# Two-layer hybrid diffusion transformer with RWKV, convolution, pooling and Fourier mixers

A Trainium2 kernel in Tile, and a series of changes to it. Each change is traced through the code, then its result is given.

The kernel runs two layers over an image segment of 1024 tokens and a context segment of 256, with activations split into high and low float32r parts for the TensorE products. In `rwkv2` ten pairs of 128-token blocks pass through generators (`prep`, `inner`, `front_b`, `finish`) which `_Weave` advances one yield per `W.step()`, 14 steps per iteration, and `chain`, which advances at every second step, while a filler generator emits the other mixers' work between them. Long-lived SBUF tiles come from rings made by `rg`, which reuse the same tiles in turn, and small triangular blocks are re-laid out through DRAM tiles such as `Ad` and `Td`. The order in which the generators emit instructions is the program order; the framework derives every read-after-write, write-after-read and write-after-write wait from it and grants slots at first writes.

## The inputs

The reference program's inputs, by name, type and shape:

~~~text
x: float32 [1, 1024, 1024]
c: float32 [1, 1024]
ctx: float32 [1, 256, 1024]
c_ctx: float32 [1024]
w_mod: float32 [2, 1024, 6144]
b_mod: float32 [2, 6144]
norm1_g: float32 [2, 1024]
norm2_g: float32 [2, 1024]
w_in: float32 [2, 1024, 2176]
w_out: float32 [2, 1024, 1024]
rwkv_mu_prev: float32 [2, 1152]
rwkv_mu_next: float32 [2, 1152]
rwkv_w0: float32 [2, 2, 256]
rwkv_w2: float32 [2, 2, 64, 256]
rwkv_a0: float32 [2, 2, 256]
rwkv_a2: float32 [2, 2, 64, 256]
rwkv_g2: float32 [2, 128, 256]
rwkv_k_k: float32 [2, 256]
rwkv_k_a: float32 [2, 256]
rwkv_r_k: float32 [2, 4, 64]
rwkv_gn_w: float32 [2, 256]
rwkv_gn_b: float32 [2, 256]
pool_w: float32 [2, 4, 64, 64]
pool_scale: float32 [2, 256]
fourier_w: float32 [2, 256, 256]
conv_dw_w: float32 [2, 31, 256]
conv_dw_b: float32 [2, 256]
conv_ln_g: float32 [2, 256]
conv_ln_b: float32 [2, 256]
conv_pw: float32 [2, 256, 256]
ffn_w_in: float32 [2, 1024, 5632]
ffn_w_out: float32 [2, 2816, 1024]
final_norm_g: float32 [1024]
~~~

## The kernel

This version passes the check below. Parts that the changes do not touch are left out, as marked.

~~~python
import math
from contextlib import contextmanager
import numpy as np
import concourse.bass as bass
from concourse import mybir
F32 = mybir.dt.float32
F32R = mybir.dt.float32r
AF = mybir.ActivationFunctionType
ALU = mybir.AluOpType
PSUM = bass.MemoryType.PSUM
DRAM = bass.MemoryType.DRAM
L = 2
D = 1024
T = 1024
TC = 256
NK = 8
NIN = 17
G = 256
NFF = 22
GRID_W = 64
TBS = [("x", 0, 512), ("x", 512, 512), ("c", 0, 256)]
EC = math.exp(-0.5)
PASS = 1e-3 / 2.4
GAPS = 14
MLAG = 3
CLAG = (4, 1, 2)
TAPS = 8
PREPG = 8
WRING = 3
F2 = 8
M2 = 4
T2 = 73
SPRI = 1000
OLAG = 4
SIDEP = 2
MODP = 2
MODPE = ((3, 0),)
MK = 7
FR = "c2"
FILL = ((2.6, 1.2, 0.9), (2.3, 1.0, 0.9))
LA = 2
NC = 14
ORD = (1, 0)
OFILL = (1.0, 0.3, 0.8, 1.0)
LOP = (0, 2, 4)
SPV = ("11", "T1", "T2")
FF2 = ((0, 4), (4, 8), (8, 12), (12, 16), (16, 18), (18, 22))
POOL_W = (2, 4, 8, 16)
CB_GL, CB_R, CB_K, CB_V, CB_W, CB_A, CB_POOL, CB_FOUR, CB_CA, CB_CB = 0, 1, 3, 5, 7, 8, 9, 11, 13, 15
PV = [("n1g", 8), ("n2g", 8), ("bmod", 48), ("mup", 9), ("mun", 9), ("w0", 4), ("a0", 4), ("kk", 2), ("ka", 2),
      ("rk", 2), ("gnw", 2), ("gnb", 2), ("psc", 2), ("dwb", 2), ("lng", 2), ("lnb", 2), ("dww", 62)]
PV_OFF, _o = {}, 0
for _n, _w in PV:
    PV_OFF[_n] = _o
    _o += _w
PV_N = _o
CV = [("ident", 128), ("ones", 128), ("blk", 128), ("hs", 512), ("mask", 128), ("c64", 128), ("s64", 128), ("pinv", 2),
# ... lines 58 to 62 left out
CV_N = _o
def tile_hybrid_dit(tc, I, out, dbg=None, nlayers=L):
    nc = tc.nc
    from contextlib import ExitStack
    es = ExitStack()
    with es:
        cpool = es.enter_context(tc.tile_pool(name="cpool", bufs=1))
        big = es.enter_context(tc.tile_pool(name="big", bufs=1))
        pps = es.enter_context(tc.tile_pool(name="pps", bufs=1, space=PSUM))
        dr = es.enter_context(tc.tile_pool(name="dr", bufs=1, space=DRAM))
        K = _Kernel(tc, nc, cpool, big, pps, dr, I, out, dbg)
        K.run(nlayers)
class _Kernel:
    NB = {"t2": T2, "f2": F2, "c2": 10, "cp": 2, "m2": M2, "ps": 2, "pb": 2, "pc": 2, "pf": 2}
    NG = 2
    def __init__(s, tc, nc, cpool, big, pps, dr, I, out, dbg):
        s.tc, s.nc, s.cpool, s.big, s.pps, s.dr, s.I, s.out, s.dbg = tc, nc, cpool, big, pps, dr, I, out, dbg
        s.n = s.ngp = s.ndense = 0
        s.lo_eng = nc.vector
    def nm(s, base):
        s.n += 1
        return f"{base}{s.n}"
    def t2(s, dt=F32, tag="t2"):
        return s.big.tile([128, 512], dt, tag=tag, name=s.nm(tag + "_"), bufs=s.NB[tag])
    def f2(s, dt=F32):
        return s.t2(dt, "f2")
    def g(s):
        return s.big.tile([128, 128], F32, tag="g", name=s.nm("g_"), bufs=s.NG)
    def gg(s):
        return s.big.tile([128, 256], F32, tag="gg", name=s.nm("gg_"), bufs=2)
    def ps(s, tag="ps"):
        return s.pps.tile([128, 512], F32, tag=tag, name=s.nm(tag + "_"), bufs=s.NB[tag])
    def gps(s):
        s.ngp += 1
        return s.ps(("ps", "pc", "pb")[s.ngp % 3])
    def rows(s, nrow, segs, tag="t2"):
        res = [[None, None, None] for _ in range(nrow)]
        for r in res:
# ... lines 101 to 119 left out
    def mm(s, o, l, r, start, stop):
        s.nc.tensor.matmul(o, l, r, start=start, stop=stop)
    @contextmanager
    def ahead(s, by):
        s.tc.cur_priority -= by
        yield
        s.tc.cur_priority += by
    def dump(s, name, ap, off=0):
        if s.dbg and name in s.dbg:
            w = ap.shape[-1]
            s.nc.sync.dma_start(s.dbg[name][:, off:off + w], ap)
    def lab(s, x):
        s.label = x
        if s.dbg is not None:
            s.dbg.setdefault("_labs", []).append((s.nc.cur_bb.bb.instructions[-1].name, x))
    def consts(s):
        nc = s.nc
        s.fg = s.cpool.tile([128, 8], F32, name="fg")
        s.cc = s.cpool.tile([128, 8, 2], F32, name="cc")
        nc.sync.dma_start(s.cc, s.I["cc"])
        s.sc = s.cpool.tile([128, 8, 2], F32, name="sc")
        nc.scalar.activation(s.sc, s.cc, AF.Silu)
        s.pv = [s.cpool.tile([128, PV_N], F32, name=f"pv{l}") for l in range(L)]
        cv = s.cpool.tile([128, CV_N], F32, name="cv")
# ... lines 144 to 148 left out
        s.mod = [s.cpool.tile([128, 2, 48], F32, name=f"mod{l}") for l in range(L)]
        s.dv = []
        for l in range(L):
            d = s.cpool.tile([128, 85], F32, name=f"dv{l}")
            t = s.cpool.tile([128, 9], F32, name=f"dvt{l}")
# ... lines 154 to 161 left out
        s.A = [s.cpool.tile([128, 2, 2, 8], F32, name=f"A{l}") for l in range(L)]
    def P(s, l, n, j=None):
        o = PV_OFF[n]
        w = dict(PV)[n]
        return s.pv[l][:, o:o + w] if j is None else s.pv[l][:, o + j:o + j + 1]
    def mod_tile(s, l, j, half, k, tag):
        w = s.t2(tag=tag if l or j > 1 or k < MK else "m2")
        s.nc.sync.dma_start(w, s.I["wmod"][l, 2 * j + half, k // 2][:, (k % 2) * 512:(k % 2 + 1) * 512])
        return w
# ... lines 171 to 198 left out
    def mod_sum(s, l, j, half, dve, lag=0, tag="t2", atag=None):
# ... lines 200 to 225 left out
        s.mod_done(l, j, half, pt, nt)
    def mod_step(s):
        s.nmod += 1
        if s.nmod % MODP == 0:
            for m in list(s.mods):
                x = next(m, 0)
                if x == 0:
                    s.mods.remove(m)
                elif x is None:
                    break
    def wsplit(s, raw, tag="f2", eng=None):
        hi, lo = [s.t2(F32R, tag)[:, :raw.shape[-1]] for _ in range(2)]
        s.split(raw, hi, lo, eng)
        return hi, lo
    def wload(s, src, lo=0, hi=1024, tag="f2", eng=None, rtag="m2"):
        r = []
        for o in range(lo, hi, 512):
# ... lines 243 to 247 left out
        return r
    def wload2(s, src, cb, f0):
        raw = s.t2(tag="m2")
        s.nc.sync.dma_start(raw.rearrange("p (c n) -> p c n", c=2),
                            src[cb:cb + 2, :, f0 * 128:f0 * 128 + 256].rearrange("c p n -> p c n"))
        hl = s.wsplit(raw)
        return [[tuple(x[:, (2 * c + i) * 128:(2 * c + i + 1) * 128] for x in hl) for i in range(2)] for c in range(2)]
    def gemm(s, ps, w, acts, n):
        last = len(acts) - 1
        for i, ((wh, wl), (ah, al)) in enumerate(zip(w, acts)):
            s.mm(ps[:, :n], wh, ah, i == 0, False)
            s.mm(ps[:, :n], wh, al, False, False)
            s.mm(ps[:, :n], wl, ah, False, i == last)
    def split(s, src, hi, lo, eng=None):
        s.nc.scalar.copy(hi, src)
        (eng or s.lo_eng).tensor_tensor(lo, src, hi.bitcast(F32), ALU.subtract)
    def rstd_g(s, parts, n, nch, epscol, heads, ptag, tiles):
        nc = s.nc
        w = n // 4
        lhs = s.C["blk"][:, 48:80] if heads else s.C["ones"][:, 0:32]
        if len(parts) > 2:
            ps = s.ps(ptag)
        for j, a in enumerate(parts):
            sq = tiles(j)
            nc.scalar.activation(sq[:, :n], a, AF.Square)
            if len(parts) > 2:
                for g in range(4):
                    s.mm(ps[32 * g:32 * g + 32, :w], lhs, sq[:, g * w:(g + 1) * w], j == 0, j == len(parts) - 1)
            elif j:
                nc.vector.tensor_tensor(acc[:, :n], acc[:, :n], sq[:, :n], ALU.add)
            else:
                acc = sq
        yield
        if len(parts) <= 2:
            ps = s.ps(ptag)
            for g in range(4):
                s.mm(ps[32 * g:32 * g + 32, :w], lhs, acc[:, g * w:(g + 1) * w], True, True)
        r = tiles(len(parts))
        nc.scalar.activation(r[:, :w], ps[:, :w], AF.Sqrt, bias=s.C["eps"][:, epscol:epscol + 1], scale=1.0 / nch)
        nc.vector.reciprocal(r[:, :w], r[:, :w])
        yield
        yield
        ps = s.ps(ptag)
        for g in range(4):
            s.mm(ps[:, g * w:(g + 1) * w], s.C["hs"][:, g * 128:(g + 1) * 128], r[:, :w], True, True)
        return ps[:, :n]
    def rstd(s, *a):
        g = s.rstd_g(*a)
        while True:
            try:
                next(g)
            except StopIteration as e:
                return e.value
    def norm_r(s, h, tb, tag="ps", sq="t2"):
        return s.rstd([h[k][tb] for k in range(NK)], TBS[tb][2], D, 0, False, tag, lambda j: s.t2(tag=sq))
    def norm_tb(s, l, ni, h, tb, act, r=None):
        if r is None:
            r = s.norm_r(h, tb)
        for _ in s.norm_g(l, ni, h, tb, act, r):
            pass
# ... lines 308 to 319 left out
    def shift(s, l, cb, u, o):
# ... lines 321 to 328 left out
        if u[0] is not None:
            nc.vector.scalar_tensor_tensor(o[1][:, 0:1], u[0][:, 511:512], mp, o[1][:, 0:1], ALU.mult, ALU.add)
            nc.vector.scalar_tensor_tensor(o[0][:, 511:512], u[1][:, 0:1], mn, o[0][:, 511:512], ALU.mult, ALU.add)
    def dense(s, l, cb, acts, segs, tag="pf"):
        w = s.wload(s.I["win"][l, cb])
        s.u = u = s.rows(1, segs)[0]
        for tb in range(3):
            if u[tb] is not None:
                yield from s.dense_tb(w, u, acts, tb, tag)
# ... lines 338 to 350 left out
    def first(s, l):
        F = _Rwkv()
        F.w = [s.wload(s.I["win"][l, cb], tag="t2" if l else "f2", rtag="m2" if l else FR) for cb in (CB_W, CB_A)]
        F.u = [s.rows(1, ("x", "c"))[0] for _ in range(2)]
        return F
    def first_tb(s, F, acts, tb):
        s.lab("first")
        for b in range(2):
            for _ in s.dense_tb(F.w[b], F.u[b], acts, tb, "pf"):
                pass
    def spill(s, rows, dst):
        for tb, (_, o, n) in enumerate(TBS):
            if rows[tb] is not None:
                s.nc.sync.dma_start(dst[:, 512 * tb:512 * tb + n], rows[tb])
    def conv1(s, l, R, acts, segs, tag):
        nc = s.nc
        R.hc = []
        for b in range(2):
# ... lines 369 to 372 left out
            for tb in range(3):
                if ua[tb] is not None:
                    nc.scalar.activation(s.u[tb], s.u[tb], AF.Tanh, scale=0.5)
                    nc.vector.scalar_tensor_tensor(ua[tb], s.u[tb], 1.0, ua[tb], ALU.add, ALU.mult)
            d = s.dr.tile([128, 1280], F32, name=s.nm("hc"))
            s.spill(ua, d)
            R.hc.append(d)
        R.conv1 = True
    def rest(s, l, R, acts, segs):
        nc = s.nc
        R.pu, R.eo = [], {}
        for b in range(2):
            s.lab("v")
            yield from s.dense(l, CB_V + b, acts, ("x", "c"))
            s.spill(s.shifted(l, CB_V + b, s.u, ("x", "c")), R.rows["v"][:, b, :])
        for b in range(2):
            s.lab("pool1")
            yield from s.dense(l, CB_POOL + b, acts, segs)
            d = s.dr.tile([128, 1280], F32, name=s.nm("pu"))
            s.spill(s.u, d)
            R.pu.append(d)
        R.pool1 = True
        for b in range(2):
            s.lab("four1")
            yield from s.dense(l, CB_FOUR + b, acts, segs)
            s.four1(R, b, s.u, segs)
        s.lab("gate")
        yield from s.dense(l, CB_GL, acts, R.segs_r)
        o = s.shifted(l, CB_GL, s.u, R.segs_r)
        for a in o:
            if a is not None:
                nc.scalar.activation(a, a, AF.Tanh, scale=0.5)
                nc.gpsimd.tensor_scalar(a, a, 0.5, 0.5, ALU.mult, ALU.add)
        s.spill(o, R.gl)
    BLOCKS = [("x", 0, 352), ("x", 352, 352), ("x", 704, 320), ("c", 0, 256)]
    def window(s, src, seg, o, m, halo, tag):
        n, base = (1024, 0) if seg == "x" else (256, 1024)
        w = s.t2(tag=tag)
        lo, hi = max(o - halo, 0), min(o + m + halo, n)
        a, b = lo - o + halo, hi - o + halo
        if a:
            s.nc.gpsimd.memset(w[:, 0:a], 0.0)
        if b < m + 2 * halo:
            s.nc.gpsimd.memset(w[:, b:m + 2 * halo], 0.0)
        s.nc.sync.dma_start(w[:, a:b], src[:, base + lo:base + hi])
        return w
    def conv2(s, l, R, segs, swB, ymix):
# ... lines 420 to 474 left out
    def ystore(s, k, o, y, ymix):
        s.nc.sync.dma_start(ymix[k][:, o:o + y.shape[-1]], y)
        s.dump(f"y{k}", y, o)
    def pool(s, l, R, segs, swA, ymix):
# ... lines 479 to 481 left out
        for b in range(2):
            for seg, o, m_ in s.BLOCKS:
# ... lines 484 to 487 left out
                W = m_ + 16
# ... lines 489 to 521 left out
    def four1(s, R, b, u, segs):
        nc = s.nc
        for seg in segs:
            H = 512 if seg == "x" else 128
            a0, a1 = (u[0], u[1]) if seg == "x" else (u[2][:, 0:128], u[2][:, 128:256])
            ev, od = s.t2()[:, :H], s.t2()[:, :H]
            nc.scalar.copy(ev[:, 0:1], a0[:, 0:1])
            nc.scalar.copy(od[:, 0:1], a1[:, 0:1])
            nc.vector.tensor_tensor(ev[:, 1:H], a0[:, 1:H], a1[:, H - 1:0:-1], ALU.add)
            nc.vector.tensor_tensor(od[:, 1:H], a0[:, 1:H], a1[:, H - 1:0:-1], ALU.subtract)
            R.eo[seg, b] = e = s.dr.tile([128, 2 * H], F32, name=s.nm("eo"))
            nc.sync.dma_start(e[:, 0:H], ev)
            nc.sync.dma_start(e[:, H:2 * H], od)
    def four2(s, R, segs, swB, ymix):
# ... lines 536 to 545 left out
        for seg in segs:
            s.lab("four2")
            n = 1024 if seg == "x" else 256
            H = n // 2
# ... lines 550 to 588 left out
            for part in range(2):
# ... lines 590 to 597 left out
                for b in range(2):
# ... lines 599 to 616 left out
                    else:
                        s.ystore(4 + b, 1024, yt[:, 0:256], ymix)
    def shifted(s, l, cb, u, segs):
        o = s.rows(1, segs)[0]
        s.shift(l, cb, u, o)
        return o
    def rwkv1(s, l, R, first, acts, segs, segs_r, swA, ymix, start):
# ... lines 624 to 627 left out
        R.rows = {n: s.dr.tile([128, 2, 1280], F32, name=s.nm("rw")) for n in ("wa", "k", "kn", "r", "v")}
        R.gl = s.dr.tile([128, 1280], F32, name=s.nm("rw"))
# ... lines 630 to 637 left out
        def pr(cb, segs):
            weave(s.dense(l, cb, acts, segs, "pc"))
            return s.shifted(l, cb, s.u, segs)
# ... lines 641 to 684 left out
    def rwkv2(s, R, fill):
        hss = [("c", i) for i in range(2)] + [("x", i) for i in range(8)]
        N = len(hss)
        F = [s.stage(R, *h) for h in hss]
        W = s.weave
        W.filler = fill
        tx = {}
        for it in range(-3, N):
# ... lines 693 to 696 left out
            ch = iter(())
            if it >= 0:
                if it + 1 < N:
                    s.states(R, F[it + 1])
                ch = s.chain(R, F[it], F[it + 1] if it + 1 < N else None)
            for g in range(GAPS):
                if g == 0:
                    if 0 <= it + 1 < N:
                        if it == -1:
                            s.states(R, F[0])
                            for h in range(2):
                                s.nc.gpsimd.memset(F[0].VS[h][64 * h:64 * h + 64, :], 0.0)
                        tb_ = W.start(s.front_b(R, F[it + 1]))
                    if it >= 1 and F[it - 1].rd:
                        W.start(s.finish(R, F[it - 1]))
                if g == GAPS // 2 and 0 <= it + 2 < N:
                    F[it + 2].v = s.slices(R, "v", F[it + 2], "v")
                if g == max(PREPG - 8, 0) and it + 3 < N:
                    s.loads(R, F[it + 3])
                if g == PREPG and it + 3 < N:
                    tp = W.start(s.prep(R, F[it + 3]))
                if g == (PREPG + 8) % 16:
                    j = it + 2 + (PREPG < 8)
                    if 0 <= j < N:
                        tx[j] = W.start(s.inner(R, F[j]))
                if g % 2 == 0:
                    W.next(ch, None)
                W.step()
                W.fill(FILL[R.l][min(max(it + 2, 0), 2)])
            for _ in ch:
                pass
            for t in (tb_ if 0 <= it + 1 < N else None, tx.get(it + 2), tp if it + 3 < N else None):
                W.drain(t)
        s.lo_eng = s.nc.vector
        if F[-1].rd:
            W.start(s.finish(R, F[-1]))
        while W.live:
            W.step()
            W.fill(FILL[R.l][2])
    def rg(s, R, name, depth, tag="t2"):
        ring = R.rings.setdefault(name, [[], 0])
        if len(ring[0]) < depth:
            ring[0].append(s.t2(tag=tag))
        ring[1] += 1
        return ring[0][(ring[1] - 1) % depth]
    def stage(s, R, seg, i):
        F = _Rwkv()
        F.seg, F.i, F.ne = seg, i, (2 if seg == "c" else 8)
        F.e = [i, F.ne - 1 - i]
        F.off = 1024 if seg == "c" else 0
        F.rd = seg in R.segs_r
        return F
    def slices(s, R, name, F, ring):
        v = s.rg(R, ring, 1).rearrange("q (b d t) -> q b d t", b=2, d=2)
        for d in range(2):
            o = F.off + 128 * F.e[d]
            s.nc.sync.dma_start(v[:, :, d, :], R.rows[name][:, :, o:o + 128])
        return v
    def loads(s, R, F):
        F.wa, F.k, F.kn = [s.slices(R, n, F, n) for n in ("wa", "k", "kn")]
        if F.rd:
            F.r = s.slices(R, "r", F, "r")
    @staticmethod
    def nat(v, b, d, rev=True):
        return v[:, b, d, ::-1] if d and rev else v[:, b, d, :]
    @staticmethod
    def nat2(v, d):
        return v[:, :, d, ::-1] if d else v[:, :, d, :]
    def prep(s, R, F):
        nc = s.nc
        l = R.l
        rd, nat = F.rd, s.nat
        dp = lambda t_: t_.rearrange("q (d p t) -> q d p t", d=2, p=2)
        s.lab(f"rprep.{F.seg}{F.i}")
        sg, av = s.rg(R, "sg", 1), s.rg(R, "av", 1)
        s.lab(f"rprep.{F.seg}{F.i}")
        psd = [s.ps(), s.ps()]
        for j, wt in enumerate((R.swA[0][:, 256:512], R.swA[1][:, 0:256])):
            for p in range(2):
                o = (2 * j + p) * 128
                for d in range(2):
                    s.mm(psd[d][:, o:o + 128], wt[64 * d:64 * d + 64, p * 128:(p + 1) * 128], nat(F.wa, j, d)[64 * d:64 * d + 64, :], True, True)
        for d in range(2):
            ps = psd[d]
# ... lines 781 to 790 left out
        iP, Pt, kd = s.rg(R, "iP", 1), s.rg(R, "Pt", 1), sg
        F.Pt = Pt
        nc.vector.tensor_tensor_scan(iP, R.smask, sg, 0.0, ALU.mult, ALU.add)
        nc.scalar.activation(Pt, iP, AF.Exp, scale=-0.5 * EC)
        nc.scalar.activation(iP, iP, AF.Exp, scale=0.5 * EC)
        F.PC = s.big.tile([128, 8], F32, tag="pcs", name=s.nm("pcs"), bufs=5)
        nc.gpsimd.tensor_scalar(F.PC, Pt.rearrange("q (u t) -> q u t", t=64)[:, :, 63], 1.0, 0.0, ALU.mult, ALU.add)
        for p in range(2):
            nc.scalar.activation(dp(kd)[:, :, p, :], dp(av)[:, :, p, :], AF.Identity, scale=s.dv[l][:, 21 + p:22 + p], bias=s.dv[l][:, 9 + p:10 + p])
        yield
        F.KR = [s.rg(R, f"KR{d}", 4) for d in range(2)]
        F.BK = BK = [s.rg(R, f"BK{d}", 1) for d in range(2)]
        for d in range(2):
            s.lab(f"rprep.{F.seg}{F.i}")
            KRv = F.KR[d].rearrange("q (c p j t) -> q c p j t", c=2, p=2, j=2)
            kn = s.nat2(F.kn, d)
            nc.vector.tensor_tensor(dp(kd)[:, d], dp(kd)[:, d], s.nat2(F.k, d), ALU.mult)
            nc.gpsimd.tensor_tensor(dp(av)[:, d], dp(av)[:, d], kn, ALU.mult)
            ct = lambda a: a.rearrange("q p (c t) -> q c p t", c=2)
            k2, P2 = ct(kn), ct(dp(Pt)[:, d])
            for p in range(2):
                nc.vector.scalar_tensor_tensor(KRv[:, :, p, 0, 1:64], k2[:, :, p, 1:64], -2.0, P2[:, :, p, 0:63], ALU.mult, ALU.mult)
            nc.gpsimd.tensor_scalar(KRv[:, :, :, 0, 0:1], k2[:, :, :, 0:1], -2.0, 0.0, ALU.mult, ALU.add)
            if rd:
                nc.vector.tensor_tensor(KRv[:, :, :, 1, :], ct(s.nat2(F.r, d)), P2, ALU.mult)
            BKv = BK[d].rearrange("q (c p j t) -> q p c j t", c=2, p=2, j=2)
            cv = lambda t_: t_.rearrange("q (d p c t) -> q d p c t", d=2, p=2, c=2)[:, d]
            for h in range(2):
                rows = slice(64 * h, 64 * h + 64)
                nc.vector.tensor_tensor(BKv[rows, :, :, 1 - h, :], cv(kd)[rows], cv(iP)[rows], ALU.mult)
                nc.gpsimd.tensor_tensor(BKv[rows, :, :, h, :], cv(av)[rows], cv(iP)[rows], ALU.mult)
            yield
        s.lab(f"rprep.{F.seg}{F.i}")
        if rd:
            ks = s.rg(R, "ks", 1)
            nc.gpsimd.tensor_scalar(dp(ks)[:, 0], dp(kd)[:, 0], 1.0, 0.0, ALU.mult, ALU.add)
            nc.gpsimd.tensor_scalar(dp(ks)[:, 1], dp(kd)[:, 1, :, ::-1], 1.0, 0.0, ALU.mult, ALU.add)
            R.store["k", F.seg, F.i] = s.dr.tile([128, 512], F32, name=s.nm("ks"))
            nc.sync.dma_start(R.store["k", F.seg, F.i], ks)
        F.dg = [Pt, s.rg(R, "dg", 1)]
        for d in range(2):
# ... lines 832 to 834 left out
    def inner(s, R, F):
        nc = s.nc
        BK = F.BK
        N = 128 if F.rd else 64
        F.W = [[s.rg(R, f"W{h}{d}", WRING) for d in range(2)] for h in range(2)]
        Ad = s.dr.tile([2, 2, 4, 2, 32, 32], F32, name=s.nm("Ad"))
        for d in range(2):
            s.lab(f"rX.{F.seg}{F.i}")
            psh = [s.ps(), s.ps()]
            for u in range(4):
                for h in range(2):
                    rows = slice(64 * h, 64 * h + 64)
                    s.mm(psh[h][:, u * 128:u * 128 + N], BK[d][rows, u * 128:(u + 1) * 128], F.KR[d][rows, u * 128:u * 128 + N], True, True)
            for h in range(2):
                ps = psh[h]
                W = F.W[h][d].rearrange("q (u n) -> q u n", n=128)
                nc.vector.tensor_tensor(W[:, :, 0:N], ps.rearrange("q (u n) -> q u n", n=128)[:, :, 0:N],
                                        s.C["mask"][:, 0:N].unsqueeze(1).broadcast_to([128, 4, N]), ALU.mult)
                for b in range(2):
                    r0 = 64 * h + 32 * b
                    nc.sync.dma_start(Ad[b, d, :, h].rearrange("u j i -> j u i"), W[r0:r0 + 32, :, 32 * b:32 * b + 32])
            yield
        As = [s.rg(R, f"As{a}", 1) for a in range(2)]
        Adf = Ad.rearrange("b d u h j i -> (b d u h) (j i)")
        for a in range(2):
            nc.sync.dma_start(As[a], Adf[:, a * 512:(a + 1) * 512].unsqueeze(0).broadcast_to([4, 32, 512]))
        F.T = [s.rg(R, f"T{h}", 3) for h in range(2)]
        for d in range(2):
            s.lab(f"rtr.{F.seg}{F.i}")
            ps = s.ps()
            for u in range(4):
                nc.tensor.transpose(ps[:, u * 128:(u + 1) * 128], F.dg[d][:, u * 128:(u + 1) * 128], s.C["ident"])
            for h in range(2):
                nc.scalar.copy(F.T[h][:, d * 256:(d + 1) * 256].rearrange("q (u n) -> q u n", n=64),
                               ps.rearrange("q (u h n) -> q u h n", u=4, h=2)[:, :, h, :])
            yield
            yield
        s.lab(f"rsolve.{F.seg}{F.i}")
        Tt = s.rg(R, "Tt", 2)
        nc.gpsimd.tensor_scalar(Tt[:, 0:256], s.C["tinit"], 1.0, 0.0, ALU.mult, ALU.add)
        U = s.g()
        def at(t, o, *dims):
            return bass.AP(t.tensor, t.offset + o, [t.ap[0], *dims])
        for a in range(2):
            e, x = (nc.vector, nc.gpsimd)[a], As[a][:, :]
            D = lambda o, *dims: at(x, 16 * a + o, [132, 4], *dims)
            t = lambda o, *dims: at(U[:, :], 64 + 16 * a + o, [4, 4], *dims)
            nc.gpsimd.memset(at(x, 16 * a, [33, 16]), 1.0)
            with s.ahead(SPRI):
                e.tensor_tensor(t(0, [1, 2]), D(34, [33, 2]), D(1, [33, 2]), ALU.mult)
                e.tensor_tensor(D(2), D(2), t(0), ALU.add)
                e.tensor_tensor(t(2, [1, 2]), D(35, [32, 2]), D(1, [1, 2]), ALU.mult)
                e.tensor_tensor(D(3), D(3), t(2), ALU.add)
                e.tensor_tensor(D(3, [32, 2]), D(3, [32, 2]), t(3, [-2, 2]), ALU.add)
        T_ = Tt[:, :]
        tmp = Tt[:, 256:512]
        for b in range(8):
            x, r0, m = As[b // 4][:, :], 4 * b, b + 1
            o = (r0 % 16) * 32 + r0
            with s.ahead(SPRI):
                tv = tmp[:, 0:16 * m].rearrange("p (m q k) -> p m q k", q=4, k=4)
                nc.vector.tensor_tensor(tv, at(x, o, [0, m], [1, 4], [32, 4]), at(T_, r0, [32, m], [0, 4], [1, 4]), ALU.mult)
                nc.vector.tensor_reduce(at(T_, r0, [32, m], [1, 4]), tv, mybir.AxisListType.X, ALU.add)
                n = 28 - r0
                if n:
                    tv = tmp[:, 0:4 * m * n].rearrange("p (m i k) -> p m i k", i=n, k=4)
                    uv = U[:, 0:m * n].rearrange("p (m i) -> p m i", i=n)
                    ti = at(T_, r0 + 4, [32, m], [1, n])
                    nc.vector.tensor_tensor(tv, at(x, o + 4, [0, m], [1, n], [32, 4]), at(T_, r0, [32, m], [0, n], [1, 4]), ALU.mult)
                    nc.vector.tensor_reduce(uv, tv, mybir.AxisListType.X, ALU.add)
                    nc.vector.tensor_tensor(ti, ti, uv, ALU.add)
            yield
            s.lab(f"rsolve.{F.seg}{F.i}")
        Td = s.dr.tile([2, 8, 2, 32, 32], F32, name=s.nm("Td"))
        nc.sync.dma_start(Td.rearrange("b u h (m par) i -> par (b u h) m i", par=4), Tt[:, 0:256])
        F.TT = s.rg(R, "TT", 3)
        TTv = F.TT.rearrange("q (u i) -> q u i", i=64)
        for h in range(2):
            for b in range(2):
                r0 = 64 * h + 32 * b
                nc.sync.dma_start(TTv[r0:r0 + 32, :, 32 * b:32 * b + 32], Td[b, :, h].rearrange("u c i -> c u i"))
            nc.gpsimd.memset(TTv[64 * h + 32:64 * h + 64, :, 0:32], 0.0)
    def states(s, R, F):
        F.VS, F.UV = [[s.rg(R, f"{n}{h}", 2) for h in range(2)] for n in ("VS", "UV")]
    def front_b(s, R, F):
        nc = s.nc
        s.lab(f"rtr.{F.seg}{F.i}")
        vr = s.rg(R, "tmp", 4)
        for p in range(2):
            nc.scalar.copy(vr[:, p * 128:(p + 1) * 128], s.nat(F.v, p, 1))
        yield
        ps = s.ps("pb")
        for d in range(2):
            s.lab(f"rtr.{F.seg}{F.i}")
            for c in range(2):
                for p in range(2):
                    src = vr[:, p * 128:(p + 1) * 128] if d else F.v[:, p, 0, :]
                    o = (d * 4 + c * 2 + p) * 64
                    for h in range(2):
                        rows, oth = slice(64 * h, 64 * h + 64), slice(64 - 64 * h, 128 - 64 * h)
                        s.mm(ps[oth, o:o + 64], src[rows, c * 64:(c + 1) * 64], s.C["ident"][rows, 64 * h:64 * h + 64], True, True)
            if d == 0:
                yield
        for h in range(2):
            oth = slice(64 - 64 * h, 128 - 64 * h)
            nc.scalar.copy(F.VS[h][oth, :], ps[oth, :])
            nc.scalar.copy(F.UV[h][oth, :], ps[oth, :])
        for _ in range(MLAG):
            yield
        yield
        yield
        s.lab(f"rmerge.{F.seg}{F.i}")
        tm = s.rg(R, "tmp", 4)
        T1, Wm = tm[:, 0:256], tm[:, 256:512]
        TTv = F.TT.rearrange("q (u i) -> q u i", i=64)
        nc.vector.transpose(T1.rearrange("q (u i) -> q u i", i=32), TTv[:, :, 0:32])
        yield
        yield
        s.lab(f"rmerge.{F.seg}{F.i}")
        ps = s.ps("pb")
        for u in range(8):
            for h in range(2):
                ra, rb = slice(64 * h, 64 * h + 32), slice(64 * h + 32, 64 * h + 64)
                o = (u % 4) * 128
                s.mm(ps[rb, u * 32:(u + 1) * 32], F.W[h][u // 4][ra, o + 32:o + 64], T1[ra, u * 32:(u + 1) * 32], True, True)
        for h in range(2):
            rb = slice(64 * h + 32, 64 * h + 64)
            nc.scalar.copy(Wm[rb, :], ps[rb, 0:256])
        for d in range(2):
            for h in range(2):
                rows = slice(64 * h, 64 * h + 64)
                v = lambda t_: t_[rows].rearrange("q (u n) -> q u n", n=128)[:, :, 0:64]
                nc.sync.dma_start(v(F.W[h][d]), v(F.KR[d]))
        yield
        yield
        s.lab(f"rmerge.{F.seg}{F.i}")
        ps = s.ps("pb")
        for u in range(8):
            for h in range(2):
                ra, rb = slice(64 * h, 64 * h + 32), slice(64 * h + 32, 64 * h + 64)
                s.mm(ps[ra, u * 32:(u + 1) * 32], Wm[rb, u * 32:(u + 1) * 32], TTv[rb, u, 32:64], True, True)
        for h in range(2):
            ra = slice(64 * h, 64 * h + 32)
            nc.scalar.copy(TTv[ra, :, 32:64], ps[ra, 0:256].rearrange("q (u i) -> q u i", i=32))
    def chain(s, R, F, nxt):
        nc = s.nc
        own = [slice(0, 64), slice(64, 128)]
        DPH = [(d, p, h) for d in range(2) for p in range(2) for h in range(2)]
# ... lines 983 to 988 left out
        for c in range(2):
# ... lines 990 to 997 left out
            G_ = s.gg()
# ... lines 999 to 1035 left out
    def finish(s, R, F):
# ... lines 1037 to 1041 left out
        if F.i < F.ne // 2:
            R.store["y", F.seg, F.i] = s.dr.tile([128, 512], F32, name=s.nm("yb"))
            nc.sync.dma_start(R.store["y", F.seg, F.i], F.y)
            return
        y, ks = F.y, s.rg(R, "ksum", 1)
        w = [s.rg(R, "tmp", 4) for _ in range(2)]
        nc.sync.dma_start(ks, R.store["k", F.seg, F.i])
        for w_, n in zip(w, "yk"):
            nc.sync.dma_start(w_, R.store[(n,) + key])
        r_, v_ = s.slices(R, "r", F, "rr"), s.slices(R, "v", F, "vv")
        gl = s.rg(R, "gg", 1)[:, 0:256].rearrange("q (d t) -> q d t", d=2)
        for d in range(2):
            o = F.off + 128 * F.e[d]
            nc.sync.dma_start(gl[:, d, :], R.gl[:, o:o + 128])
        yield
        yield
        lab()
        for t_, w_ in ((y, w[0]), (ks, w[1])):
            hv = lambda a: a.rearrange("q (d n) -> q d n", d=2)
            nc.vector.tensor_tensor(hv(t_), hv(t_), hv(w_)[:, ::-1, :], ALU.add)
        dp = lambda t_: t_.rearrange("q (d p t) -> q d p t", d=2, p=2)
        yield
        lab()
        ps = s.ps("pb")
        s.mm(ps, s.C["blk"], y, True, True)
        nc.vector.scalar_tensor_tensor(y, ps, -1.0 / 64, y, ALU.mult, ALU.add)
        for p in range(2):
            nc.vector.scalar_tensor_tensor(dp(ks)[:, :, p, :], r_[:, p], s.P(l, "rk", p), dp(ks)[:, :, p, :], ALU.mult, ALU.mult)
        yield
        lab()
        ps = yield from s.rstd_g([y], 512, 64, 2, True, "pb", lambda j: w[j])
        lab()
        nc.vector.tensor_tensor(y, y, ps, ALU.mult)
        for p in range(2):
            nc.scalar.activation(dp(y)[:, :, p, :], dp(y)[:, :, p, :], AF.Identity, scale=s.P(l, "gnw", p), bias=s.P(l, "gnb", p))
        ps = s.ps("pb")
        s.mm(ps, s.C["blk"], ks, True, True)
        yield
        lab()
        nc.vector.tensor_tensor(dp(ks), dp(ps), v_.rearrange("q p d t -> q d p t"), ALU.mult)
        nc.vector.tensor_tensor(y, y, ks, ALU.add)
        ps = s.ps("pb")
        for d in range(2):
            for p in range(2):
                s.mm(dp(ps)[:, d, p, :], R.swA[0][:, p * 128:(p + 1) * 128], gl[:, d, :], True, True)
        yield
        lab()
        nc.vector.tensor_tensor(y, y, ps, ALU.mult)
        for d in range(2):
            to = F.off + 128 * F.e[d]
            for p in range(2):
                nc.sync.dma_start(R.ymix[p][:, to:to + 128], dp(y)[:, d, p, :])
                s.dump(f"y{p}", dp(y)[:, d, p, :], to)
        if F.seg == "c":
            R.ctx = True
    def run(s, nlayers):
# ... lines 1098 to 1137 left out
        for l in range(nlayers):
# ... lines 1139 to 1142 left out
            ymix = [s.dr.tile([128, 1280], F32, name=s.nm("ymix")) for k in range(NK)]
            ho = [s.dr.tile([128, 1280], F32, name=s.nm("ho")) for k in range(NK)]
            hd = [s.dr.tile([128, 1280], F32, name=s.nm("hd")) for _ in range(NK)]
            def start(h=h):
                for i in range(2):
                    nc.sync.dma_start(swA[i], s.I["swA"][l][:, i * 512:(i + 1) * 512])
                    nc.sync.dma_start(swB[i], s.I["swB"][l][:, i * 512:(i + 1) * 512])
                for tb in tbs:
                    for k in range(NK):
                        n = TBS[tb][2]
                        nc.sync.dma_start(hd[k][:, 512 * tb:512 * tb + n], h[k][tb])
            hid = [s.dr.tile([128, 1280], F32, name=s.nm("hid")) for _ in range(NFF)]
            h2, acts2 = [[None] * 3 for _ in range(NK)], [[None] * 3 for _ in range(NK)]
            s.lab("rwkvproj")
            R = _Rwkv()
            R.conv1 = R.pool1 = R.rest2 = R.sided = R.ctx = False
            def fill():
                for x in s.rest(l, R, acts, segs):
                    s.mod_step()
                    yield x
                assert not s.mods
                R.rest2 = True
                yield from s.four2(R, segs, swB, ymix)
                while not R.sided or not (last or R.ctx):
                    yield None
                for tb in tbs[::-1]:
                    yield from s.outp(l, tb, hd, ho, ymix)
                if not last:
                    yield from norm2c()
                    for f in range(NC):
                        yield from s.ffn1_ctx(l, f, [a[2] for a in acts2], hid[f])
            def norm2c():
                for _ in range(2):
                    yield
                s.lab("norm2")
                hc = s.rows(NK, ("c",))
                for k in range(NK):
                    h2[k][2] = hc[k][2]
# ... lines 1181 to 1188 left out
            def side():
                yield from s.conv2(l, R, segs, swB, ymix)
                yield from s.pool(l, R, segs, swA, ymix)
                while len(s.weave.tails):
                    yield
                R.sided = True
# ... lines 1195 to 1215 left out
            B = {n: [None] * 4 for n in ("11", "21", "22", "T1", "T2", "T3", "T4")}
# ... lines 1217 to 1282 left out
    def ffn1_acts(s, l, h, B):
        nc = s.nc
        X = [[None] * 2 for _ in range(NK)]
        def sp(n, k, x):
            B[n][k] = hl = s.t2(F32R), s.t2(F32R)
            nc.scalar.copy(hl[0], x)
            (nc.vector if n in SPV else nc.gpsimd).tensor_tensor(hl[1], x, hl[0].bitcast(F32), ALU.subtract)
# ... lines 1290 to 1320 left out
        def load(f):
            r = []
            for o, q in ((0, 0), (NFF, 0), (NFF, 1), (0, 1)):
                t = s.t2(tag="c2")
                nc.sync.dma_start(t, s.I["ffin"][l, o + f][:, q * 512:(q + 1) * 512])
                r.append(t)
            return r
        def sp(x):
            hi, lo = s.t2(F32R, "f2"), s.t2(F32R, "f2")
            nc.scalar.copy(hi, x)
            s.nw += 1
            (nc.gpsimd if s.nw % 7 in LOP else nc.vector).tensor_tensor(lo, x, hi.bitcast(F32), ALU.subtract)
            return hi, lo
# ... lines 1334 to 1356 left out
        def take():
            while len(q) <= LA:
                w = next(wg, None)
                if w is None:
                    break
                q.append(w)
            return q.pop(0)
        def prod(w, b):
            ps = s.gps()
            part(ps, w, b, True, True)
            return ps
        def part(ps, w, b, start, stop):
            wh, wl = w
            for k in range(4):
                c = slice(k * 128, (k + 1) * 128)
                s.mm(ps, wh[:, c], b[k][0], start and k == 0, False)
                s.mm(ps, wh[:, c], b[k][1], False, False)
                s.mm(ps, wl[:, c], b[k][0], False, stop and k == 3)
# ... lines 1375 to 1446 left out
    def mod_next(s):
        while s.mods:
            if next(s.mods[0], 0) == 0:
                s.mods.pop(0)
            else:
                break
    def outp(s, l, tb, hi_, ho, ymix):
        nc = s.nc
        seg, _, n = TBS[tb]
        t, ks = (0, range(2, NK)) if seg == "x" else (1, range(NK))
        s.lab("outp")
        acts = []
        for k in ks:
            y = s.t2()[:, :n]
            nc.sync.dma_start(y, ymix[k][:, 512 * tb:512 * tb + n])
            if seg == "c":
                a = s.t2(F32R, "c2")
                a = a[:, 0:256], a[:, 256:512]
            else:
                a = s.t2(F32R, "c2"), s.t2(F32R, "c2" if k < 6 else "cp")
            s.split(y, *a)
            acts.append(a)
            yield 0.1
        for _ in range(OLAG):
            yield None
        for cb in range(NK):
            s.lab("outp")
            w = s.wload(s.I["wout"][l, cb], ks[0] * 128)
            r = s.t2()[:, :n]
            nc.sync.dma_start(r, hi_[cb][:, 512 * tb:512 * tb + n])
# ... lines 1477 to 1487 left out
    def final(s, h, tb):
        nc = s.nc
        r = s.norm_r(h, tb)
        for k in range(NK):
            y = s.t2()
            nc.vector.scalar_tensor_tensor(y, h[k][tb], s.fg[:, k:k + 1], r, ALU.mult, ALU.mult)
            nc.sync.dma_start(s.out[:, k, 512 * tb:512 * tb + 512], y)
    def resid(s, l, gj, cb, tb, w, acts, h):
        seg, _, n = TBS[tb]
        t = 0 if seg == "x" else 1
        ps = s.gps()
        s.gemm(ps, w, acts, n)
        s.nc.vector.scalar_tensor_tensor(h[cb][tb], ps[:, :n], s.mod[l][:, t, gj * 8 + cb:gj * 8 + cb + 1],
                                         h[cb][tb], ALU.mult, ALU.add)
class _Rwkv:
    pass
class _Weave:
    def __init__(s, k, fill):
        s.k, s.live, s.labs, s.tails, s.filler, s.owed = k, [], {}, [], fill, 0.0
    def next(s, g, end):
        s.k.lab(s.labs.get(g, s.k.label))
        r = next(g, end)
        s.labs[g] = s.k.label
        if r is end and g in s.tails:
            s.tails.remove(g)
        return r
    def start(s, g, tail=False):
        s.live.append(g)
        if tail:
            s.tails.append(g)
        return g
    def step(s):
        for g in list(s.live):
            if s.next(g, s) is s:
                s.live.remove(g)
    def drain(s, g):
        while g in s.live:
            if s.next(g, s) is s:
                s.live.remove(g)
    def fill(s, cost):
        s.owed += cost
        while s.filler is not None and s.owed > 0:
            c = s.next(s.filler, s)
            if c is s:
                s.filler = None
            elif c is None:
                s.owed = 0.0
                break
            else:
                s.owed -= c
def _chan(a):
    a = np.asarray(a)
    c = a.shape[-1]
    return np.moveaxis(a.reshape(a.shape[:-1] + (c // 128, 128)), -1, 0)
def _const_arrays():
    cv = np.zeros((128, CV_N), np.float32)
    def put(n, a):
        cv[:, CV_OFF[n]:CV_OFF[n] + a.shape[1]] = a
# ... lines 1546 to 1568 left out
    def enc(p):
        a = np.arange(p, dtype=np.float32)[:, None] * om[None, :].astype(np.float32)
        return np.concatenate([np.sin(a), np.cos(a)], axis=-1).astype(np.float32)
# ... lines 1572 to 1593 left out
    for seg, n in (("x", T), ("c", TC)):
        H = n // 2
# ... lines 1596 to 1609 left out
def _pack(i):
    i = {k: np.asarray(v) for k, v in i.items()}
    A = _const_arrays()
# ... lines 1613 to 1615 left out
    def wt(w):
        l, k, c = w.shape
        return w.reshape(l, k // 128, 128, c // 128, 128).transpose(0, 3, 2, 1, 4).reshape(l, c // 128, 128, k)
# ... lines 1619 to 1624 left out
    G_ = lambda n: np.moveaxis(_chan(i[n]), 1, 0)
# ... lines 1626 to 1643 left out
def kernel(**inputs):
# ... lines 1645 to 1649 left out
    for name, a in _pack(inputs).items():
        arrays[f"in_{name}"] = a
        I[name] = nc.dram_tensor(f"in_{name}", a.shape, mybir.dt.from_np(a.dtype), kind="ExternalInput").ap()
    out = nc.dram_tensor("out_0", (128, NK, T), F32, kind="ExternalOutput").ap()
# ... lines 1654 to 1659 left out
~~~

## The check

Each version is built for the chip and then run in the instruction-level simulator with its race detector on. The run must end, and the outputs must be finite and agree with the reference within bounds. A version can fail by a data race (a PSUM bank conflict among them), a semaphore race, a deadlock, NaN or inf, wrong values, a read of memory that it has not written, or a refusal by the build. The simulator fills memory that was never written with NaN and refuses most reads of bytes that still belong to an earlier tile. Tile gives a tile its slot at its first write; tiles of one tag take their slots in the order in which the code first writes them, while other ready work may be reordered; a deadlock over slots is found when the kernel is built.

## Change 1, to the kernel above

~~~diff
--- before.py
+++ after.py
@@ -22,7 +22,9 @@
 EC = math.exp(-0.5)
 PASS = 1e-3 / 2.4
 GAPS = 14
-MLAG = 3
+MLAG = 6
+SLAG = 3
+FLAG = 4
 CLAG = (4, 1, 2)
 TAPS = 8
 PREPG = 8
@@ -34,7 +36,7 @@
 OLAG = 4
 SIDEP = 2
 MODP = 2
-MODPE = ((3, 0),)
+MODPE = ((2, 1), (3, 0), (4, 1))
 MK = 7
 FR = "c2"
 FILL = ((2.6, 1.2, 0.9), (2.3, 1.0, 0.9))
@@ -124,6 +126,8 @@
         s.tc.cur_priority -= by
         yield
         s.tc.cur_priority += by
+    def pin(s, i):
+        return s.tc.keep_in_program_order(i)
     def dump(s, name, ap, off=0):
         if s.dbg and name in s.dbg:
             w = ap.shape[-1]
@@ -259,8 +263,9 @@
             s.mm(ps[:, :n], wh, al, False, False)
             s.mm(ps[:, :n], wl, ah, False, i == last)
     def split(s, src, hi, lo, eng=None):
-        s.nc.scalar.copy(hi, src)
+        r = s.nc.scalar.copy(hi, src)
         (eng or s.lo_eng).tensor_tensor(lo, src, hi.bitcast(F32), ALU.subtract)
+        return r
     def rstd_g(s, parts, n, nch, epscol, heads, ptag, tiles):
         nc = s.nc
         w = n // 4
@@ -709,6 +714,8 @@
                         tb_ = W.start(s.front_b(R, F[it + 1]))
                     if it >= 1 and F[it - 1].rd:
                         W.start(s.finish(R, F[it - 1]))
+                if g == GAPS // 2:
+                    W.drain(tx.get(it + 1))
                 if g == GAPS // 2 and 0 <= it + 2 < N:
                     F[it + 2].v = s.slices(R, "v", F[it + 2], "v")
                 if g == max(PREPG - 8, 0) and it + 3 < N:
@@ -725,7 +732,7 @@
                 W.fill(FILL[R.l][min(max(it + 2, 0), 2)])
             for _ in ch:
                 pass
-            for t in (tb_ if 0 <= it + 1 < N else None, tx.get(it + 2), tp if it + 3 < N else None):
+            for t in (tb_ if 0 <= it + 1 < N else None, tp if it + 3 < N else None):
                 W.drain(t)
         s.lo_eng = s.nc.vector
         if F[-1].rd:
@@ -856,8 +863,6 @@
             yield
         As = [s.rg(R, f"As{a}", 1) for a in range(2)]
         Adf = Ad.rearrange("b d u h j i -> (b d u h) (j i)")
-        for a in range(2):
-            nc.sync.dma_start(As[a], Adf[:, a * 512:(a + 1) * 512].unsqueeze(0).broadcast_to([4, 32, 512]))
         F.T = [s.rg(R, f"T{h}", 3) for h in range(2)]
         for d in range(2):
             s.lab(f"rtr.{F.seg}{F.i}")
@@ -907,12 +912,15 @@
             s.lab(f"rsolve.{F.seg}{F.i}")
         Td = s.dr.tile([2, 8, 2, 32, 32], F32, name=s.nm("Td"))
         nc.sync.dma_start(Td.rearrange("b u h (m par) i -> par (b u h) m i", par=4), Tt[:, 0:256])
+        for _ in range(2):
+            yield
+        s.lab(f"rsolve.{F.seg}{F.i}")
         F.TT = s.rg(R, "TT", 3)
         TTv = F.TT.rearrange("q (u i) -> q u i", i=64)
         for h in range(2):
             for b in range(2):
                 r0 = 64 * h + 32 * b
-                nc.sync.dma_start(TTv[r0:r0 + 32, :, 32 * b:32 * b + 32], Td[b, :, h].rearrange("u c i -> c u i"))
+                s.pin(nc.scalar.dma_start(TTv[r0:r0 + 32, :, 32 * b:32 * b + 32], Td[b, :, h].rearrange("u c i -> c u i")))
             nc.gpsimd.memset(TTv[64 * h + 32:64 * h + 64, :, 0:32], 0.0)
     def states(s, R, F):
         F.VS, F.UV = [[s.rg(R, f"{n}{h}", 2) for h in range(2)] for n in ("VS", "UV")]
@@ -921,7 +929,7 @@
         s.lab(f"rtr.{F.seg}{F.i}")
         vr = s.rg(R, "tmp", 4)
         for p in range(2):
-            nc.scalar.copy(vr[:, p * 128:(p + 1) * 128], s.nat(F.v, p, 1))
+            s.pin(nc.scalar.copy(vr[:, p * 128:(p + 1) * 128], s.nat(F.v, p, 1)))
         yield
         ps = s.ps("pb")
         for d in range(2):
@@ -947,7 +955,7 @@
         tm = s.rg(R, "tmp", 4)
         T1, Wm = tm[:, 0:256], tm[:, 256:512]
         TTv = F.TT.rearrange("q (u i) -> q u i", i=64)
-        nc.vector.transpose(T1.rearrange("q (u i) -> q u i", i=32), TTv[:, :, 0:32])
+        s.pin(nc.vector.transpose(T1.rearrange("q (u i) -> q u i", i=32), TTv[:, :, 0:32]))
         yield
         yield
         s.lab(f"rmerge.{F.seg}{F.i}")
@@ -1053,12 +1061,12 @@
         for d in range(2):
             o = F.off + 128 * F.e[d]
             nc.sync.dma_start(gl[:, d, :], R.gl[:, o:o + 128])
-        yield
-        yield
+        for _ in range(FLAG):
+            yield
         lab()
         for t_, w_ in ((y, w[0]), (ks, w[1])):
             hv = lambda a: a.rearrange("q (d n) -> q d n", d=2)
-            nc.vector.tensor_tensor(hv(t_), hv(t_), hv(w_)[:, ::-1, :], ALU.add)
+            s.pin(nc.vector.tensor_tensor(hv(t_), hv(t_), hv(w_)[:, ::-1, :], ALU.add))
         dp = lambda t_: t_.rearrange("q (d p t) -> q d p t", d=2, p=2)
         yield
         lab()
@@ -1455,7 +1463,7 @@
         seg, _, n = TBS[tb]
         t, ks = (0, range(2, NK)) if seg == "x" else (1, range(NK))
         s.lab("outp")
-        acts = []
+        acts, late = [], []
         for k in ks:
             y = s.t2()[:, :n]
             nc.sync.dma_start(y, ymix[k][:, 512 * tb:512 * tb + n])
@@ -1464,8 +1472,12 @@
                 a = a[:, 0:256], a[:, 256:512]
             else:
                 a = s.t2(F32R, "c2"), s.t2(F32R, "c2" if k < 6 else "cp")
-            s.split(y, *a)
+            late.append((y, a))
             acts.append(a)
+        for _ in range(OLAG):
+            yield None
+        for y, a in late:
+            s.pin(s.split(y, *a))
             yield 0.1
         for _ in range(OLAG):
             yield None
~~~

The change adds lags and `pin` order constraints, moves the `inner` drain to mid-iteration, delays the `outp` splits, issues the `TT` loads from the scalar queue, and drops the `nc.sync` loads of `As`. Two things are to be checked: whether every element of `As` that the solve reads has been written from `Ad`, and whether `inner` sets and fills `F.TT` before `front_b` transposes it.

`As = [s.rg(R, f"As{a}", 1) for a in range(2)]` only picks two ring tiles of 512 columns. The diff deletes the `nc.sync.dma_start(As[a], ...)` lines, and `Adf` is left without a reader. The first write to `As[a]` is now `nc.gpsimd.memset(at(x, 16 * a, [33, 16]), 1.0)`; for a = 0 it writes columns 0, 33, ..., 495, which is 16 of 512. The multiply after it reads `D(34, [33, 2])` and `D(1, [33, 2])`: columns 34, 67, ... and 1, 34, ..., in steps of 33 and 132. Each is one past a multiple of 33, so none has been written.

For `F.TT`, `inner` yields 2 + 4 + 8 + 2 = 16 times before its loads, so they come in step 17. With 14 steps per iteration that is g = 2 of the next one. `front_b` yields 1 + 1 + 6 + 2 = 10 times before its transpose, which falls at g = 10, behind the drain at g = 7. This place holds.

The first `inner`, whose ring tiles are fresh, therefore multiplies bytes of `As` that nothing wrote. On a chip the solve would use stale bytes.

Verdict: it reads memory that it has not written, or goes out of bounds.

Result: the version read memory that it had not written, or went out of bounds.

~~~text
RuntimeError: Attempt to read data for sbuf tensor t2_721_3288 (id: 587) accessed memory that's uninitialized
~~~

## Change 2, to the kernel above

~~~diff
--- before.py
+++ after.py
@@ -1057,8 +1057,8 @@
         yield
         lab()
         for t_, w_ in ((y, w[0]), (ks, w[1])):
-            hv = lambda a: a.rearrange("q (d n) -> q d n", d=2)
-            nc.vector.tensor_tensor(hv(t_), hv(t_), hv(w_)[:, ::-1, :], ALU.add)
+            for d in range(2):
+                nc.vector.tensor_tensor(t_[:, d * 256:(d + 1) * 256], t_[:, d * 256:(d + 1) * 256], w_[:, (1 - d) * 256:(2 - d) * 256], ALU.add)
         dp = lambda t_: t_.rearrange("q (d p t) -> q d p t", d=2, p=2)
         yield
         lab()
~~~

The change replaces, in `finish`, each add that reads `w_` through a reversed `d` axis by two adds over explicit 256-column halves. Two things are to be checked: whether half `d` of `y` and `ks` receives half `1 - d` of its `w_`, and whether the two in-place adds together cover all 512 columns once without altering an operand that the other still reads.

At d = 0 the new line adds `w_[:, 256:512]` into `t_[:, 0:256]`; at d = 1 it adds `w_[:, 0:256]` into `t_[:, 256:512]`. The old view `hv(w_)[:, ::-1, :]` put index 1 - d of a 2 x 256 layout against index d of `hv(t_)` and kept the 256 inner columns in ascending order. The slices name the same pairs, so half `d` of `y` and of `ks` still receives half `1 - d` of its own `w_`.

The output ranges 0:256 and 256:512 are disjoint and make up 512 columns, each written once. Each add reads from `t_` only the half that it writes, at identical addresses, so the first add leaves the second half's operand alone. `w_` is only read here: its two tiles come from the `"tmp"` ring, `ks` comes from `"ksum"`, and the loads of `w_` stand earlier in `finish`.

All operands start at partition 0, no yield moves and no tile is added. The later `s.mm(ps, s.C["blk"], y, True, True)` reads both halves and so depends on both adds.

Verdict: it passes the check.

Result: the version passed the check.

## Change 3, to the kernel above

This one passes the check and is taken as given; a later change starts from it.

~~~diff
--- before.py
+++ after.py
@@ -22,7 +22,9 @@
 EC = math.exp(-0.5)
 PASS = 1e-3 / 2.4
 GAPS = 14
-MLAG = 3
+MLAG = 6
+SLAG = 3
+FLAG = 4
 CLAG = (4, 1, 2)
 TAPS = 8
 PREPG = 8
@@ -34,7 +36,7 @@
 OLAG = 4
 SIDEP = 2
 MODP = 2
-MODPE = ((3, 0),)
+MODPE = ((2, 1), (3, 0), (4, 1))
 MK = 7
 FR = "c2"
 FILL = ((2.6, 1.2, 0.9), (2.3, 1.0, 0.9))
@@ -124,6 +126,8 @@
         s.tc.cur_priority -= by
         yield
         s.tc.cur_priority += by
+    def pin(s, i):
+        return s.tc.keep_in_program_order(i)
     def dump(s, name, ap, off=0):
         if s.dbg and name in s.dbg:
             w = ap.shape[-1]
@@ -259,8 +263,9 @@
             s.mm(ps[:, :n], wh, al, False, False)
             s.mm(ps[:, :n], wl, ah, False, i == last)
     def split(s, src, hi, lo, eng=None):
-        s.nc.scalar.copy(hi, src)
+        r = s.nc.scalar.copy(hi, src)
         (eng or s.lo_eng).tensor_tensor(lo, src, hi.bitcast(F32), ALU.subtract)
+        return r
     def rstd_g(s, parts, n, nch, epscol, heads, ptag, tiles):
         nc = s.nc
         w = n // 4
@@ -709,6 +714,8 @@
                         tb_ = W.start(s.front_b(R, F[it + 1]))
                     if it >= 1 and F[it - 1].rd:
                         W.start(s.finish(R, F[it - 1]))
+                if g == GAPS // 2:
+                    W.drain(tx.get(it + 1))
                 if g == GAPS // 2 and 0 <= it + 2 < N:
                     F[it + 2].v = s.slices(R, "v", F[it + 2], "v")
                 if g == max(PREPG - 8, 0) and it + 3 < N:
@@ -868,6 +875,11 @@
                 nc.scalar.copy(F.T[h][:, d * 256:(d + 1) * 256].rearrange("q (u n) -> q u n", n=64),
                                ps.rearrange("q (u h n) -> q u h n", u=4, h=2)[:, :, h, :])
             yield
+            if not d:
+                for a in range(2):
+                    s.pin(nc.scalar.dma_start(As[a], Adf[:, a * 512:(a + 1) * 512].unsqueeze(0).broadcast_to([4, 32, 512])))
+            yield
+        for _ in range(SLAG):
             yield
         s.lab(f"rsolve.{F.seg}{F.i}")
         Tt = s.rg(R, "Tt", 2)
@@ -879,9 +891,9 @@
             e, x = (nc.vector, nc.gpsimd)[a], As[a][:, :]
             D = lambda o, *dims: at(x, 16 * a + o, [132, 4], *dims)
             t = lambda o, *dims: at(U[:, :], 64 + 16 * a + o, [4, 4], *dims)
-            nc.gpsimd.memset(at(x, 16 * a, [33, 16]), 1.0)
+            s.pin(nc.gpsimd.memset(at(x, 16 * a, [33, 16]), 1.0))
             with s.ahead(SPRI):
-                e.tensor_tensor(t(0, [1, 2]), D(34, [33, 2]), D(1, [33, 2]), ALU.mult)
+                s.pin(e.tensor_tensor(t(0, [1, 2]), D(34, [33, 2]), D(1, [33, 2]), ALU.mult))
                 e.tensor_tensor(D(2), D(2), t(0), ALU.add)
                 e.tensor_tensor(t(2, [1, 2]), D(35, [32, 2]), D(1, [1, 2]), ALU.mult)
                 e.tensor_tensor(D(3), D(3), t(2), ALU.add)
@@ -921,7 +933,7 @@
         s.lab(f"rtr.{F.seg}{F.i}")
         vr = s.rg(R, "tmp", 4)
         for p in range(2):
-            nc.scalar.copy(vr[:, p * 128:(p + 1) * 128], s.nat(F.v, p, 1))
+            s.pin(nc.scalar.copy(vr[:, p * 128:(p + 1) * 128], s.nat(F.v, p, 1)))
         yield
         ps = s.ps("pb")
         for d in range(2):
@@ -947,7 +959,7 @@
         tm = s.rg(R, "tmp", 4)
         T1, Wm = tm[:, 0:256], tm[:, 256:512]
         TTv = F.TT.rearrange("q (u i) -> q u i", i=64)
-        nc.vector.transpose(T1.rearrange("q (u i) -> q u i", i=32), TTv[:, :, 0:32])
+        s.pin(nc.vector.transpose(T1.rearrange("q (u i) -> q u i", i=32), TTv[:, :, 0:32]))
         yield
         yield
         s.lab(f"rmerge.{F.seg}{F.i}")
~~~

## Change 4, on top of change 3

~~~diff
--- before.py
+++ after.py
@@ -732,7 +732,7 @@
                 W.fill(FILL[R.l][min(max(it + 2, 0), 2)])
             for _ in ch:
                 pass
-            for t in (tb_ if 0 <= it + 1 < N else None, tx.get(it + 2), tp if it + 3 < N else None):
+            for t in (tb_ if 0 <= it + 1 < N else None, tp if it + 3 < N else None):
                 W.drain(t)
         s.lo_eng = s.nc.vector
         if F[-1].rd:
@@ -863,8 +863,6 @@
             yield
         As = [s.rg(R, f"As{a}", 1) for a in range(2)]
         Adf = Ad.rearrange("b d u h j i -> (b d u h) (j i)")
-        for a in range(2):
-            nc.sync.dma_start(As[a], Adf[:, a * 512:(a + 1) * 512].unsqueeze(0).broadcast_to([4, 32, 512]))
         F.T = [s.rg(R, f"T{h}", 3) for h in range(2)]
         for d in range(2):
             s.lab(f"rtr.{F.seg}{F.i}")
@@ -919,12 +917,15 @@
             s.lab(f"rsolve.{F.seg}{F.i}")
         Td = s.dr.tile([2, 8, 2, 32, 32], F32, name=s.nm("Td"))
         nc.sync.dma_start(Td.rearrange("b u h (m par) i -> par (b u h) m i", par=4), Tt[:, 0:256])
+        for _ in range(2):
+            yield
+        s.lab(f"rsolve.{F.seg}{F.i}")
         F.TT = s.rg(R, "TT", 3)
         TTv = F.TT.rearrange("q (u i) -> q u i", i=64)
         for h in range(2):
             for b in range(2):
                 r0 = 64 * h + 32 * b
-                nc.sync.dma_start(TTv[r0:r0 + 32, :, 32 * b:32 * b + 32], Td[b, :, h].rearrange("u c i -> c u i"))
+                s.pin(nc.scalar.dma_start(TTv[r0:r0 + 32, :, 32 * b:32 * b + 32], Td[b, :, h].rearrange("u c i -> c u i")))
             nc.gpsimd.memset(TTv[64 * h + 32:64 * h + 64, :, 0:32], 0.0)
     def states(s, R, F):
         F.VS, F.UV = [[s.rg(R, f"{n}{h}", 2) for h in range(2)] for n in ("VS", "UV")]
@@ -1065,12 +1066,12 @@
         for d in range(2):
             o = F.off + 128 * F.e[d]
             nc.sync.dma_start(gl[:, d, :], R.gl[:, o:o + 128])
-        yield
-        yield
+        for _ in range(FLAG):
+            yield
         lab()
         for t_, w_ in ((y, w[0]), (ks, w[1])):
             hv = lambda a: a.rearrange("q (d n) -> q d n", d=2)
-            nc.vector.tensor_tensor(hv(t_), hv(t_), hv(w_)[:, ::-1, :], ALU.add)
+            s.pin(nc.vector.tensor_tensor(hv(t_), hv(t_), hv(w_)[:, ::-1, :], ALU.add))
         dp = lambda t_: t_.rearrange("q (d p t) -> q d p t", d=2, p=2)
         yield
         lab()
~~~

The change drops the `nc.sync` load of `As` and the end-of-iteration drain of `inner`, delays the pinned `TT` loads, and lengthens the wait in `finish`. Two things are to be checked: whether the remaining load fills the single-slot `As` after the previous `inner`'s last read and before its own solve, and whether `F.TT` is set and filled before `front_b` reads it.

The ring `As{a}` has one tile, and successive `inner` generators start 14 steps apart, at g = 0. Each loads `As` in step 4, which is g = 3. The solve opens in step 10, after 2 + 4 + 3 yields, so `b` = 7 makes the last read of `As` in step 17, which is g = 2 of the following iteration. The next load is emitted at g = 3 there, one step later, and the write-after-read edge holds it back. The load fills 4 x 32 = 128 partitions by 512 columns six steps before its own memset and solve, so the solve meets only written bytes of its own stage.

`F.TT` is set after 2 + 4 + 3 + 8 + 2 = 19 yields, in step 20: g = 5 of the next iteration. `front_b` for that stage starts there at g = 0, yields 1 + 1 + 6 + 2 = 10 times and transposes at g = 10. `W.drain(tx.get(it + 1))` at g = 7 stands between them. Columns 0:32 of `TTv` are loaded on partitions 0-31 and 64-95 and zeroed by the memsets on the other 64, so the transpose reads only written data.

Verdict: it passes the check.

Result: the version passed the check.

## Change 5, to the kernel above

~~~diff
--- before.py
+++ after.py
@@ -725,7 +725,7 @@
                 W.fill(FILL[R.l][min(max(it + 2, 0), 2)])
             for _ in ch:
                 pass
-            for t in (tb_ if 0 <= it + 1 < N else None, tx.get(it + 2), tp if it + 3 < N else None):
+            for t in (tb_ if 0 <= it + 1 < N else None, tp if it + 3 < N else None):
                 W.drain(t)
         s.lo_eng = s.nc.vector
         if F[-1].rd:
@@ -856,8 +856,6 @@
             yield
         As = [s.rg(R, f"As{a}", 1) for a in range(2)]
         Adf = Ad.rearrange("b d u h j i -> (b d u h) (j i)")
-        for a in range(2):
-            nc.sync.dma_start(As[a], Adf[:, a * 512:(a + 1) * 512].unsqueeze(0).broadcast_to([4, 32, 512]))
         F.T = [s.rg(R, f"T{h}", 3) for h in range(2)]
         for d in range(2):
             s.lab(f"rtr.{F.seg}{F.i}")
~~~

The change removes the end-of-iteration drain of `inner` in `rwkv2` and the `nc.sync` loads that copy `Adf` into `As`. Two things are to be checked: whether `inner`, advanced by `W.step` alone, sets and fills `F.TT` before `front_b` uses it, and whether every element of `As` that the solve reads has been written.

`inner` for stage `it + 2` starts at g = 0 of iteration `it` and receives 14 steps there. It yields 2 + 4 + 8 = 14 times before `F.TT = s.rg(R, "TT", 3)`, so step 15, at g = 0 of the next iteration, sets `F.TT` and emits its loads and memsets. `front_b` for that stage starts at that g = 0, behind `inner` in `live`, and yields 1 + 1 + 3 + 2 = 7 times. Its transpose comes in step 8, at g = 7. The first place holds without the drain.

`As[a]` is a ring tile of 512 columns, and the removed lines were the ones that copied `Adf` into it. The first write left is `nc.gpsimd.memset(at(x, 16 * a, [33, 16]), 1.0)`: 16 columns, for a = 0 the multiples of 33 up to 495. The next instruction multiplies `D(34, [33, 2])` by `D(1, [33, 2])`, columns 34, 67, ... and 1, 34, .... All of these are one past a multiple of 33, and no instruction has written them.

The first `inner` thus reads unwritten bytes of `As`. On a chip it would solve with leftover data.

Verdict: it reads memory that it has not written, or goes out of bounds.

Result: the version read memory that it had not written, or went out of bounds.

~~~text
RuntimeError: Attempt to read data for sbuf tensor t2_721_3310 (id: 589) accessed memory that's uninitialized
~~~
